# A change to a kernel

A Trainium2 kernel in Tile for eight cores. Each change is traced through the code before it is run; then its result is given, and at the end why.

## The inputs

From the reference program:

~~~python
D_MODEL = 2048
BATCH = 1
SEQ = 256
DEPTH = 2
CHUNK = 64
Q_BLOCK = 128
SB_HEADS = 6
SB_HEAD_DIM = 128
SB_WIDTH = SB_HEADS * SB_HEAD_DIM
SSM_WIDTH = D_MODEL // 4
SSM_GROUP = 16
SSM_GROUPS = SSM_WIDTH // SSM_GROUP
SSM_STATE = 64
DSA_HEADS = 6
DSA_HEAD_DIM = 128
DSA_WIDTH = DSA_HEADS * DSA_HEAD_DIM
IDX_HEADS = 16
IDX_DIM = 64
DSA_MAX_TOPK = 256
REL_BUCKETS = 32
REL_MAX_DIST = 128
D_MIX = SB_WIDTH + SSM_WIDTH + DSA_WIDTH
D_FF = 5504
CONV_WIDTH = 3
N_MOD = 6
LN_EPS = 1e-5
DEEPNORM_ALPHA = (2 * DEPTH) ** 0.25
DEEPNORM_BETA = (8 * DEPTH) ** -0.25
IN_SIZES = (SB_WIDTH, SB_WIDTH, SB_WIDTH, SSM_WIDTH, DSA_WIDTH, DSA_WIDTH, DSA_WIDTH,
            IDX_HEADS * IDX_DIM, IDX_DIM, IDX_HEADS)
IN_COLS = sum(IN_SIZES)
IN_SPLIT_POINTS = tuple(int(s) for s in np.cumsum(IN_SIZES)[:-1])
kernel_name = "hybrid_sb_s5_dsa_deepnorm_adaln_trunk"
~~~

The reference program's inputs, by name, type and shape, before any split over the cores:

~~~text
x: bfloat16 [1, 256, 2048]
c: bfloat16 [1, 2048]
w_ada: bfloat16 [2, 2048, 12288]
b_ada: bfloat16 [2, 12288]
w_in: bfloat16 [2, 2048, 6224]
w_out: bfloat16 [2, 2048, 2048]
ssm_a_re: bfloat16 [2, 32, 64]
ssm_a_im: bfloat16 [2, 32, 64]
ssm_log_dt: bfloat16 [2, 32]
ssm_b_re: bfloat16 [2, 32, 64, 16]
ssm_b_im: bfloat16 [2, 32, 64, 16]
ssm_c_re: bfloat16 [2, 32, 16, 64]
ssm_c_im: bfloat16 [2, 32, 16, 64]
ssm_d: bfloat16 [2, 32, 16]
w_glu: bfloat16 [2, 512, 512]
b_glu: bfloat16 [2, 512]
rel_bias: bfloat16 [32, 6]
ln1_g: bfloat16 [2, 2048]
ln1_b: bfloat16 [2, 2048]
w_up: bfloat16 [2, 2048, 11008]
conv_w: bfloat16 [2, 3, 11008]
conv_b: bfloat16 [2, 11008]
w_down: bfloat16 [2, 5504, 2048]
ln2_g: bfloat16 [2, 2048]
ln2_b: bfloat16 [2, 2048]
~~~

## The kernel

This version passes the check below. Parts that the changes do not touch are left out, as marked.

~~~python
import math
from itertools import islice
import ml_dtypes
import numpy as np
import concourse.bass as bass
from concourse import mybir
BF = mybir.dt.bfloat16
F32 = mybir.dt.float32
AF = mybir.ActivationFunctionType
OP = mybir.AluOpType
AX = mybir.AxisListType
SYNC = mybir.DependencyInfo(mybir.DependencyClass.Sync, mybir.DependencyReason.DATA)
P = 128
T = 256
D = 2048
KT = 16
NFF = 688
NEG = -1e30
ALPHA = 4.0 ** 0.25
SC = 128 ** -0.5
EPS = 1e-5
MAGIC = 12582912.0
CORE = ("core_a", "core_b", "hbm")
GROUPS = [list(range(8))]
Q_OFF = dict(sbq=0, sbk=768, sbv=1536, ssm=2304, dq=2816, dk=3584, dv=4352, iq=5120, ik=6144, iw=6208)
# ... lines 26 to 39 left out
def _bucket(rel):
    n = abs(rel)
    b = n if n < 8 else 8 + sum(n >= x for x in (12, 16, 23, 32, 46, 64, 91))
    return b + (16 if rel > 0 else 0)
def _consts():
# ... lines 45 to 56 left out
    tau = np.tile(np.arange(T, dtype=np.float32)[None], (P, 1))
# ... lines 58 to 80 left out
def kernel(tc, ins, outs):
# ... lines 82 to 89 left out
    def within(v, hi):
        return nc.s_assert_within(v, 0, hi, skip_runtime_bounds_check_because="the core index is in range(8)")
    head = within(pid - (pid >= 6) - (pid >= 7) * (pid - 6), 5)
    isx = pid >= 6
    bias_scr = nc.dram_tensor("bias_scr", [P, 511], BF)
    def coll(out, in_, stream, **pat):
        with tc.collective(replica_groups=GROUPS, shared_outs=[out], sems=1, stream=stream) as cc:
            inc = cc.remote_dma_broadcast_einops(out, in_, remote_sem=cc.sems[0], **pat)
            cc.wait_inc(cc.sems[0], inc, acquire=[out])
    with (
        tc.sbuf_pool(name="cst", bufs=1) as cst,
        tc.sbuf_pool(name="wts", bufs=1) as wp,
        tc.sbuf_pool(name="work", bufs=1) as wk,
        tc.psum_pool(name="ps", bufs=1) as psp,
        nc.allow_non_contiguous_dma(reason="small parameter loads"),
    ):
        def psum(shape=(P, 512), dtype=F32, tag="mm", name="psmm"):
            return psp.tile(list(shape), dtype, tag=tag, bufs=4 if tag == "mm" else 2, name=name)
        def ptr(shape, dtype=BF):
            return psp.tile(list(shape), dtype, tag="tr", bufs=2, name="pstr")
        def tt(o, a, b, op, eng=dve):
            eng.tensor_tensor(o, a, b, op)
        c16 = cst.tile([16, 128], BF, name="c16")
        sp.dma_start(out=c16[:], in_=ins["c"][0].rearrange("(k p) -> k p", p=128))
        rbc = cst.tile([32, 1], BF, name="rbc")
        pool.dma_start(out=rbc[:], in_=ins["rel_bias"][:, bass.ds(head, 1)])
        pc = cst.tile([P, 513], F32, name="pc")
        own = cst.tile([P, P], BF, name="own")
        cb = cst.tile([P, 1280], BF, name="cb")
        act.dma_start(out=cb[:], in_=cb_d[:, :])
        barow = cst.tile([12, 256], BF, name="barow")
        act.dma_start(out=barow[:], in_=ins["b_ada"][:, :].rearrange("l (m f) -> (l m) f", m=6)[:, bass.ds(pid * 256, 256)])
        ident, negu, negones = cb[:, 0:128], cb[:, 128:256], cb[:, 256:384]
        sbneg, onehot = cb[:, 384:768], cb[0:32, 768:1279]
        NB = 12
        chain = []
        def wdma(out, in_):
            i = sp.dma_start(out=out, in_=in_)
            if len(chain) >= 4:
                tc.add_manual_dep(i.ins, chain[-4].ins.name, SYNC, reason="bounded weight prefetch")
            chain.append(i)
        def cols(dst, src, off, n):
            parts = 4 if n >= 256 else 2
            kk = KT // parts
            for h in range(parts):
                wdma(dst[:, h * kk:(h + 1) * kk, :], src[h * kk * P:(h + 1) * kk * P, bass.ds(off, n)].rearrange("(k p) f -> p k f", p=P))
        def ld_ada(t, l, m):
            cols(t[:, :, 0:256], ins["w_ada"][l], pid * 256 + m * D, 256)
        def ld_win0(t, l):
            cols(t[:, :, 0:64], ins["w_in"][l], pid * 64 + Q_OFF["ssm"], 64)
            cols(t[:, :, 64:128], ins["w_in"][l], Q_OFF["ik"], 64)
        def ld_winq(t, l, half):
            for j, nm in enumerate((("dq", "dk"), ("sbq", "sbk"))[half]):
                base = Q_OFF[nm]
                off = pid * 128 + base + isx * (Q_OFF["iq"] + 128 * (2 * half + j) - base - 768) + (pid >= 7) * 384
                cols(t[:, :, 128 * j:128 * j + 128], ins["w_in"][l], within(off, 6208 - 128), 128)
        def ld_winv(t, l):
            cols(t[:, :, 0:128], ins["w_in"][l], head * 128 + Q_OFF["sbv"], 128)
            cols(t[:, :, 128:256], ins["w_in"][l], head * 128 + Q_OFF["dv"], 128)
            cols(t[:, :, 256:272], ins["w_in"][l], Q_OFF["iw"], 16)
        def ld_wout(t, l, i):
            f = t[:].rearrange("p k f -> p (k f)")
            if i == 0:
                wdma(out=f[:, 0:D], in_=ins["w_out"][l, bass.ds(head * 128, 128), :])
                wdma(out=f[:, D:2 * D], in_=ins["w_out"][l, bass.ds(head * 128 + 1280, 128), :])
            else:
                wdma(out=f[0:64, 0:D], in_=ins["w_out"][l, bass.ds(pid * 64 + 768, 64), :])
        def ld_wup(t, l, i):
            src = ins["w_up"][l]
            if i < 4:
                cols(t[:, :, 0:256], src, pid * NFF + (i // 2) * 256 + (i % 2) * 5504, 256)
            elif i == 4:
                cols(t[:, :, 0:128], src, pid * NFF + 512, 128)
                cols(t[:, :, 128:256], src, pid * NFF + 512 + 5504, 128)
            else:
                cols(t[:, :, 0:48], src, pid * NFF + 640, 48)
                cols(t[:, :, 48:112], src, pid * NFF + 6128, 64)
        def ld_wdn(t, l, i):
            f = t[:].rearrange("p k f -> p (k f)")
            src = ins["w_down"][l]
            for j in range(2):
                k = 2 * i + j
                n = P if k < 5 else 48
                wdma(out=f[0:n, j * D:(j + 1) * D], in_=src[k * P:k * P + n, :])
        dskb = cst.tile([64, 4], BF, name="dskb")
        wglu = cst.tile([64, 2, 8, 64], BF, name="wglu")
        flag, adm = pc[:, 0:1], pc[0:16, 1:513].rearrange("p (m t) -> p m t", m=2)
        lnrow = cst.tile([P, P], BF, name="lnrow")
        xob = cst.tile([P, 2, T], BF, name="xob")
        cwT = [None, None]
        allrows = [{}, {}]
        def ld_mix():
            sp.dma_start(out=own[:], in_=own_d[bass.ds(pid, 1), :, :].rearrange("o p f -> (o p) f"))
            sp.dma_start(out=pc[:], in_=pc_d[bass.ds(pid, 1), :, :].rearrange("o p f -> (o p) f"))
            sp.dma_start(out=dskb[:, 0:2], in_=ins["ssm_d"].rearrange("l g h -> (g h) l"))
            sp.dma_start(out=dskb[:, 2:4], in_=ins["b_glu"].rearrange("l f -> f l"))
            for l in range(2):
                sp.dma_start(out=wglu[:, l], in_=ins["w_glu"][l].rearrange("(r p) f -> p r f", p=64))
        def ld_ln(l):
            if l == 0:
                for t, nm in enumerate(("ln1_g", "ln1_b", "ln2_g", "ln2_b")):
                    sp.dma_start(out=lnrow[t * 32:(t + 1) * 32, :], in_=ins[nm][:, :].rearrange("l (k p) -> (l k) p", p=P))
                xv = ins["x"][0].rearrange("(m t) (q f) -> q m t f", m=2, q=8)
                for m in range(2):
                    sp.dma_start(out=xob[:, m, :], in_=xv[:, m, bass.ds(pid * 16, 16), :])
            for nm in ("ln1_g", "ln1_b", "ln2_g", "ln2_b"):
                t = cst.tile([P, T], BF, name=f"{nm}_{l}r")
                sp.dma_start(out=t[:], in_=bass.AP(ins[nm], l * D, [[T, 8], [0, 16], [1, T]]))
                allrows[l][nm] = t
        def ld_conv(l):
            cw = wk.tile([4, 11 * P], BF, tag=f"recv{l}", name=f"cw{l}")
            pool.memset(cw[:, 1328:1408], 0.0)
            for dst, off, n in ((0, 0, 640), (640, 5504, 640), (1280, 640, 48), (1344, 6144, 48)):
                sp.dma_start(out=cw[0:3, dst:dst + n], in_=ins["conv_w"][l][:, bass.ds(pid * NFF + off, n)])
                sp.dma_start(out=cw[3:4, dst:dst + n], in_=ins["conv_b"][l:l + 1, bass.ds(pid * NFF + off, n)])
            cwT[l] = cw
        hooks = {("win", 0, 3): (ld_mix,), ("wout", 0, 1): (lambda: ld_ln(0), lambda: ld_conv(0), lambda: ld_conv(1)), ("wup", 0, 5): (lambda: ld_ln(1),)}
        stream = []
        for l in range(2):
            if l == 0:
                stream += [(("ada", 0, m), ld_ada, (0, m)) for m in (0, 1)]
            stream += [(("win", l, 0), ld_win0, (l,)), (("win", l, 1), ld_winq, (l, 0)), (("win", l, 2), ld_winq, (l, 1)), (("win", l, 3), ld_winv, (l,))]
            stream += [(("ada", l, m), ld_ada, (l, m)) for m in (2, 3, 4, 5)]
            stream += [(("wout", l, i), ld_wout, (l, i)) for i in range(2)]
            if l == 0:
                stream += [(("ada", 1, m), ld_ada, (1, m)) for m in (0, 1)]
            stream += [(("wup", l, i), ld_wup, (l, i)) for i in range(6)]
            stream += [(("wdn", l, i), ld_wdn, (l, i)) for i in range(3)]
        W = {}
        pos = dict(next=0, done=0)
        def fill(limit=99):
            while pos["next"] < min(len(stream), pos["done"] + NB, limit):
                key, fn, args = stream[pos["next"]]
                W[key] = wp.tile([P, KT, 272], BF, tag="w", bufs=NB, name="w_" + "_".join(map(str, key)))
                fn(W[key], *args)
                for h in hooks.get(key, ()):
                    h()
                pos["next"] += 1
        def done(*key):
            assert stream[pos["done"]][0] == key, (stream[pos["done"]][0], key)
            pos["done"] += 1
            fill()
        fill(2)
        xin = [wk.tile([P, D], BF, tag=f"recv{m}", name=f"xin{m}") for m in range(2)]
        for m in range(2):
            wdma(xin[m][:], ins["x"][0, m * P:(m + 1) * P, :])
        fill()
        cf = cst.tile([P, 572], F32, name="cf")
        act.dma_start(out=cf[:], in_=cf_d[:, :])
        identf, bo, tau, sel16 = cf[:, 0:128], cf[:, 128:256], cf[:, 256:512], cf[:, 512:528]
        hmask, bmb, bmc = cf[:, 528:560].rearrange("p (r h) -> p r h", r=2), cf[:, 560:568], cf[0:64, 568:572]
        a_re = cst.tile([P, 4], BF, name="a_re")
        a_im = cst.tile([P, 4], BF, name="a_im")
        ldt = cst.tile([P, 4], BF, name="ldt")
        pool.dma_start(out=a_re[:], in_=ins["ssm_a_re"].rearrange("l (i g) p -> (g p) (l i)", i=2))
        pool.dma_start(out=a_im[:], in_=ins["ssm_a_im"].rearrange("l (i g) p -> (g p) (l i)", i=2))
        for g in range(2):
            src = ins["ssm_log_dt"]
            pool.dma_start(
                out=ldt[64 * g:64 * g + 64, :],
                in_=src[:, :].rearrange("l (i g) -> g (l i)", g=2)[g:g + 1, :].to_broadcast([64, 4]),
            )
        b_re = cst.tile([P, 4, 16], BF, name="b_re")
        b_im = cst.tile([P, 4, 16], BF, name="b_im")
        pool.dma_start(out=b_re[:], in_=ins["ssm_b_re"].rearrange("l (i g) p h -> (g p) (l i) h", i=2))
        pool.dma_start(out=b_im[:], in_=ins["ssm_b_im"].rearrange("l (i g) p h -> (g p) (l i) h", i=2))
        c_re = cst.tile([64, 2, 64], BF, name="c_re")
        c_im = cst.tile([64, 2, 64], BF, name="c_im")
        pool.dma_start(out=c_re[:], in_=ins["ssm_c_re"].rearrange("l g h p -> (g h) l p"))
        pool.dma_start(out=c_im[:], in_=ins["ssm_c_im"].rearrange("l g h p -> (g h) l p"))
        eps_t = cst.tile([P, 1], F32, name="eps_t")
        dve.memset(eps_t[:], EPS)
        mhalf = cst.tile([P, 1], F32, name="mhalf")
# ... lines 263 to 265 left out
        cond = cst.tile([P, KT], BF, name="cond")
        csg = cst.tile([P, KT], F32, name="csg")
# ... lines 268 to 273 left out
        ba = cst.tile([P, 2, 12], F32, name="ba")
        dve.tensor_copy(ba[:], bap[:])
        modn = {l: cst.tile([P, 6, KT], F32, name=f"modn{l}") for l in range(2)}
        def ada(l, ms, stream):
            n = len(ms)
            ps = ptr([P, n * 2], F32)
            for i, m in enumerate(ms):
                w = W["ada", l, m]
                for j in range(2):
                    for k in range(KT):
                        pe.matmul(ps[:, 2 * i + j:2 * i + j + 1], lhsT=w[:, k, j * P:(j + 1) * P], rhs=cond[:, k:k + 1],
                                  start=(k == 0), stop=(k == KT - 1))
                done("ada", l, m)
            loc = cst.tile([P, n, 2], F32, name=f"mloc{l}{ms[0]}")
            dve.tensor_tensor(
                loc[:], ps[:].rearrange("p (m j) -> p m j", j=2),
                ba[:, :, l * 6 + ms[0]:l * 6 + ms[0] + n].rearrange("p j m -> p m j"), OP.add)
            allm = cst.tile([P, 8, n * 2], F32, name=f"mall{l}{ms[0]}")
            coll(allm[:], loc[:].rearrange("p m j -> p (m j)"), stream, repeat="R p f -> S p R f")
            for i, m in enumerate(ms):
                dve.tensor_scalar(
                    modn[l][:, m, :].rearrange("p (r j) -> p r j", j=2), allm[:, :, 2 * i:2 * i + 2],
                    0.0 if m in (0, 3) else 1.0, None, OP.add)
        ada(0, [0, 1], "ada")
        u0 = [wk.tile([P, KT, P], BF, tag=f"ug{m}", name=f"u0{m}") for m in range(2)]
        xT = [wk.tile([P, KT, P], BF, tag=f"part{m}", name=f"xT{m}") for m in range(2)]
# ... lines 300 to 314 left out
        def ct(name, shape=(P, 4)):
            return cst.tile(list(shape), F32, name=name)
# ... lines 317 to 323 left out
        cosT = cst.tile([P, 4, T], BF, name="cosT")
        sinT = cst.tile([P, 4, T], BF, name="sinT")
        ab_re, ab_im = ct("s_abre"), ct("s_abim")
        TWO_PI = 6.2831845
        for li in range(4):
            ph = wk.tile([P, T], F32, tag=f"r{li % 2}", name="ph")
            dve.tensor_scalar(ph[:], tau, th[:, li:li + 1], None, OP.mult)
            for dst, one, shift in ((sinT, ab_im, 0.0), (cosT, ab_re, 0.25)):
                src = ph
                if shift:
                    src = wk.tile([P, T], F32, tag=f"sq{li % 2}", name="ph2")
                    dve.tensor_scalar(src[:], ph[:], shift, None, OP.add)
                rn = wk.tile([P, T], F32, tag=f"rl{li % 2}", name="rn")
# ... lines 337 to 356 left out
        bb = [cst.tile([P, 4, 16], F32, name=f"bb{r}") for r in range(2)]
        t16 = cst.tile([P, 4, 16], F32, name="t16")
# ... lines 359 to 366 left out
        bbT = cst.tile([64, 2, 2, 2, P], BF, name="bbT")
        cT = cst.tile([P, 2, 2, 3, 64], BF, name="cT")
        def ssm_setup(l):
            pb = ptr([64, 4, P])
            for r in range(2):
                bm = wk.tile([P, 2, 4, 16], BF, tag="bm", bufs=2, name="bm")
                for i in range(2):
                    tt(bm[:, i], bb[r][:, 2 * l + i, :].unsqueeze(1).to_broadcast([P, 4, 16]),
                       bmb[:, 4 * i:4 * i + 4].unsqueeze(2).to_broadcast([P, 4, 16]), OP.mult)
                    pe.transpose(pb[:, 2 * r + i, :], bm[:, i].rearrange("p g h -> p (g h)"), ident)
            dve.tensor_copy(bbT[:, l].rearrange("p r i f -> p (r i) f"), pb[:])
            pcx = ptr([P, 4, 64])
            for r, csrc in enumerate((c_re, c_im)):
                cm = wk.tile([64, 4, 64], BF, tag="cm", bufs=2, name="cm")
                tt(cm[:], csrc[:, l, :].unsqueeze(1).to_broadcast([64, 4, 64]),
                   bmc.unsqueeze(2).to_broadcast([64, 4, 64]), OP.mult)
                for i in range(2):
                    pe.transpose(pcx[:, 2 * r + i, :], cm[:, 2 * i:2 * i + 2, :].rearrange("p h f -> p (h f)"), ident[0:64, 0:64])
            dve.tensor_copy(cT[:, l, :, 0, :], pcx[:, 0:2, :])
            dve.tensor_scalar(cT[:, l, :, 1, :], pcx[:, 0:2, :], -1.0, None, OP.mult)
            dve.tensor_scalar(cT[:, l, :, 2, :], pcx[:, 2:4, :], -1.0, None, OP.mult)
        dsk = cst.tile([64, 4], F32, name="dsk")
# ... lines 389 to 391 left out
        for l in range(2):
            mt = cst.tile([P, 2, P], F32, name=f"magt{l}")
# ... lines 394 to 397 left out
        rbias = cst.tile([P, 2, T], BF, name="rbias")
        def bias_setup():
            rb32 = cst.tile([32, P], BF, name="rb32")
            dve.tensor_copy(rb32[:], rbc[:].to_broadcast([32, P]))
            bvp = psum()
            pe.matmul(bvp[:, 0:511], lhsT=rb32[:], rhs=onehot, start=True, stop=True)
            bv = wk.tile([P, 512], BF, tag="r0", name="bv")[:, 0:511]
            dve.tensor_copy(bv[:], bvp[:, 0:511])
            pool.dma_start(out=bias_scr[:, :], in_=bv[:])
            for qb in range(2):
                pool.dma_start(out=rbias[:, qb, :], in_=bass.AP(bias_scr, 255 - 128 * qb, [[510, P], [1, T]]))
        def conv_setup(l):
            pt = ptr([P, 11, 4])
            for i in range(11):
                pe.transpose(pt[:, i, :], cwT[l][:, i * P:(i + 1) * P], ident[0:4, 0:4])
            ctile = cst.tile([P, 11, 4], F32, name=f"cwT{l}")
            dve.tensor_copy(ctile[:], pt[:])
            dve.tensor_scalar(ctile[:, 5:10], ctile[:, 5:10], 0.5, None, OP.mult)
            dve.tensor_scalar(ctile[64:112, 10], ctile[64:112, 10], 0.5, None, OP.mult)
            cwT[l] = ctile
        lnT = cst.tile([P, 4, 2, KT], F32, name="lnT")
        def ln_setup():
            lnp = ptr([P, P])
            pe.transpose(lnp[:], lnrow[:], ident)
            dve.tensor_copy(lnT[:].rearrange("p t l k -> p (t l k)"), lnp[:])
        class U0:
            def __init__(self, t):
                self.t = t
            def natural(self, m):
                pass
            def rhs(self, k):
                return self.t[:, k, :]
            lhs = rhs
        class UG:
            def __init__(self, t):
                self.t = t
            def rhs(self, k):
                return self.t[:, :, (k % 2) * 8 + k // 2, :]
            def natural(self, m):
                self.n = wk.tile([P, KT, 8, 16], BF, tag=f"part{m}", name="unat")
                dve.tensor_copy(self.n[:].rearrange("p k r a -> p r k a"), self.t[:])
            def lhs(self, k):
                return self.n[:, (k % 2) * 8 + k // 2].rearrange("p r a -> p (r a)")
        def gate_rows(l, mod, name):
            g = wk.tile([P, 2, 8, 16], F32, tag="gexp", name="gexp")
            dve.tensor_copy(g[:], modn[l][:, mod, :].rearrange("p (q j) -> p j q", j=2).unsqueeze(3).to_broadcast([P, 2, 8, 16]))
            ps = psum([P, T])
            for j in range(2):
                pe.matmul(ps[:, j * P:(j + 1) * P], lhsT=g[:, j].rearrange("p q t -> p (q t)"), rhs=identf,
                          start=(j == 0), stop=(j == 1), skip_group_check=True)
            t = wk.tile([P, T], F32, tag=name, name=name)
            act.copy(t[:], ps[:])
            return t
        def mod_scale(l, sc_m, sh_m, gsl, bsl, name):
            s = wk.tile([P, KT], F32, tag="ms", bufs=2, name=f"s{name}")
            t = wk.tile([P, KT], F32, tag="mt", bufs=2, name=f"t{name}")
            sv = s[:].rearrange("p (j q) -> p j q", j=2)
            tv = t[:].rearrange("p (j q) -> p j q", j=2)
            nat = lambda ap: ap.rearrange("p (q j) -> p j q", j=2)
            sc, sh = nat(modn[l][:, sc_m, :]), nat(modn[l][:, sh_m, :])
            dve.tensor_tensor(sv, nat(gsl), sc, OP.mult)
            dve.tensor_tensor(tv, nat(bsl), sc, OP.mult)
            dve.tensor_tensor(tv, tv, sh, OP.add)
            return s, t
        mm = lambda o, a, b, st, sp_: pe.matmul(o, lhsT=a, rhs=b, start=st, stop=sp_, skip_group_check=True)
        W2 = lambda key, l, i, c0, n: W[key, l, i // 2][:].rearrange("p k f -> p (k f)")[:, (i % 2) * D + c0:(i % 2) * D + c0 + n]
        def proj(m, lhs_list, w, box):
            part = wk.tile([P, 8, T], BF, tag=f"part{m}", name=f"part{m}")
            n = len(lhs_list)
            pss = [psum() for _ in range(4)]
            for i, (lf, kk) in enumerate(lhs_list):
                if i < n - 2:
                    for q in range(4):
                        pe.matmul(pss[q][:], lhsT=lf, rhs=w(i, q * 512, 512)[0:kk, :], start=(i == 0), stop=False)
                    yield
            for q in range(4):
                for i in (n - 2, n - 1):
                    lf, kk = lhs_list[i]
                    pe.matmul(pss[q][:], lhsT=lf, rhs=w(i, q * 512, 512)[0:kk, :], start=(i == 0), stop=(i == n - 1))
                dst = part[:, 2 * q:2 * q + 2, :].rearrange("p b f -> p (b f)")
                if q % 2:
                    act.copy(dst, pss[q][:])
                else:
                    dve.tensor_copy(dst, pss[q][:])
            yield
            recv = wk.tile([P, 8, T], BF, tag=f"recv{m}", name=f"recv{m}")
            coll(recv[:], part[:], f"rs{m}", rearrange="R (S a) b c -> S (b a) R c")
            box["recv"] = recv
            yield
        def norm(m, box, gate, xa_m, s_t, t_t, grow, brow, last):
            recv = box["recv"]
            r = wk.tile([P, T], F32, tag=f"r{m}", name="r")
            st = wk.tile([P, 2], F32, tag="st", bufs=2, name="st")
            ps = psum([P, T])
            for R in range(8):
                pe.matmul(ps[:], lhsT=ident, rhs=recv[:, R, :], start=(R == 0), stop=(R == 7))
            dve.tensor_tensor(r[:], ps[:], gate[:], OP.mult)
            dve.scalar_tensor_tensor(r[:], xa_m, ALPHA, r[:], OP.mult, OP.add, accum_out=st[:, 0:1])
            sq = wk.tile([P, T], F32, tag=f"sq{m}", name="sq")
            act.activation(sq[:], r[:], AF.Square, accum_out=st[:, 1:2])
            yield
            pst = ptr([P, 2], F32)
            pe.matmul(pst[:], lhsT=bo, rhs=st[:], start=True, stop=True)
            sm = wk.tile([P, 4], F32, tag="sm", bufs=2, name="sm")
            dve.tensor_copy(sm[:, 0:2], pst[:])
            dve.scalar_tensor_tensor(sm[:, 2:3], sm[:, 0:1], sm[:, 0:1], sm[:, 1:2], OP.mult, OP.subtract)
            dve.tensor_scalar(sm[:, 3:4], sm[:, 2:3], -1.0, EPS, OP.mult, OP.add)
            pool.tensor_tensor(sm[:, 3:4], sm[:, 3:4], mhalf[:], OP.pow)
            if not last:
                nb = wk.tile([P, T], BF, tag=f"nb{m}", name="nb")
                dve.tensor_scalar(nb[:], r[:], sm[:, 0:1], sm[:, 3:4], OP.subtract, OP.mult)
                yield
                tp = ptr([P, 2, P])
                for j in range(2):
                    pe.transpose(tp[:, j, :], nb[:, j * P:(j + 1) * P], ident)
                um = wk.tile([P, KT, 16], F32, tag=f"sq{m}", name="um")
                tt(um[:], tp[:].rearrange("p j (q t) -> p (j q) t", q=8), s_t[:].unsqueeze(2).to_broadcast([P, KT, 16]), OP.mult)
                ub = wk.tile([P, KT, 16], BF, tag=f"ub{m}", name="ub")
                tt(ub[:], um[:], t_t[:].unsqueeze(2).to_broadcast([P, KT, 16]), OP.add)
                ug = wk.tile([P, 8, KT, 16], BF, tag=f"ug{m}", name="ug")
                coll(ug[:].rearrange("p r k t -> p r (k t)"), ub[:].rearrange("p k t -> p (k t)"), f"ag{m}", repeat="R p f -> S p R f")
                box["u"] = UG(ug)
                yield
                nx = wk.tile([P, T], F32, tag=f"xa{m}", bufs=2, name="xa")
                dve.tensor_scalar(nx[:], r[:], sm[:, 0:1], sm[:, 3:4], OP.subtract, OP.mult)
                tt(nx[:], nx[:], grow[:], OP.mult)
                tt(nx[:], nx[:], brow[:], OP.add)
                box["x"] = nx[:]
                yield
                return
            nf = wk.tile([P, T], F32, tag=f"sq{m}", name="nf")
            dve.tensor_scalar(nf[:], r[:], sm[:, 0:1], sm[:, 3:4], OP.subtract, OP.mult)
            tt(nf[:], nf[:], grow[:], OP.mult)
            yo = wk.tile([P, T], BF, tag=f"nb{m}", name="yo")
            tt(yo[:], nf[:], brow[:], OP.add)
            fin = wk.tile([P, 8, T], BF, tag=f"ug{m}", name="fin")
            coll(fin[:], yo[:], f"ag{m}", repeat="R p f -> S p R f")
            ov = outs[0][0].rearrange("(m r a) (q f) -> m q a r f", m=2, r=8, q=8)
            for q in range(8):
                (sp, act)[q % 2].dma_start(out=ov[m, q], in_=fin[q * 16:q * 16 + 16])
        xa = [xob[:, m, :] for m in range(2)]
        hf = lambda m: slice(m * P, (m + 1) * P)
        def step(g, n=1):
            for _ in range(n):
                next(g, None)
        def fin(*gs):
            gs = list(gs)
            while gs:
                for g in list(gs):
                    try:
                        next(g)
                    except StopIteration:
                        gs.remove(g)
        order = tc.manual_schedule(engines={mybir.EngineType.PE})
        order.__enter__()
        U = [U0(u0[0]), U0(u0[1])]
        prev = None
        for l in range(2):
            rows = allrows[l]
            us = wk.tile([64, T], BF, name="us")
            kx = wk.tile([P, T], BF, name="kx")
            tb = wk.tile([P, 4, T], BF, name="tb")
            vn = wk.tile([P, 2, 256], BF, name="vn")
            iw = wk.tile([P, 2, 16], BF, name="iw")
            sbo = wk.tile([P, T], BF, name="sbo")
            dso = wk.tile([P, T], BF, name="dso")
            so = wk.tile([64, T], BF, name="so")
            carry = []
            st8 = [dict(), dict()]
            def qblocks(m):
                pb = psum([P, 4, P])
                for b in range(4):
                    for k in range(KT):
                        pe.matmul(pb[:, b, :], lhsT=W["win", l, 1 + b // 2][:, k, P * (b % 2):P * (b % 2) + P], rhs=U[m].rhs(k),
                                  start=(k == 0), stop=(k == KT - 1))
                    if b < 3:
                        yield
                qs = wk.tile([P, 8, 4, 16], BF, tag="qs", bufs=2, name="qs")
                dve.tensor_copy(qs[:, :, 0:2], pb[:, 0:2].rearrange("p b (s a) -> p s b a", a=16))
                act.copy(qs[:, :, 2:4], pb[:, 2:4].rearrange("p b (s a) -> p s b a", a=16))
                qr = wk.tile([P, 8, 64], BF, tag="qr", bufs=2, name="qr")
# ... lines 579 to 583 left out
            def keys(m):
                p5 = psum([P, P])
                for k in range(KT):
                    pe.matmul(p5[:], lhsT=W["win", l, 0][:, k, 0:128], rhs=U[m].rhs(k), start=(k == 0), stop=(k == KT - 1))
                act.copy(us[:, hf(m)], p5[0:64, :])
                act.copy(kx[64:128, hf(m)], p5[64:128, :])
                dve.tensor_copy(kx[0:64, hf(m)], p5[64:128, :])
                yield
            def values(m):
                U[m].natural(m)
                pv = psum([P, 272])
                for k in range(KT):
                    pe.matmul(pv[:], lhsT=U[m].lhs(k), rhs=W["win", l, 3][:, k, :], start=(k == 0), stop=(k == KT - 1))
                act.copy(iw[:, m, :], pv[:, 256:272])
                act.copy(vn[:, m, :], pv[:, 0:256])
                yield
            def scores(m):
                n = P * (m + 1)
                pw = ptr([P, 16], F32)
                pe.matmul(pw[:], lhsT=own[:], rhs=iw[:, m, :], start=True, stop=True)
                wm = wk.tile([P, 2, 16], F32, tag="wm", bufs=2, name="wm")
                tt(wm[:], hmask, pw[:].unsqueeze(1).to_broadcast([P, 2, 16]), OP.mult)
                wsel = wk.tile([P, 2], F32, tag="wsel", bufs=2, name="wsel")
                dve.reduce_sum(wsel[:], wm[:], AX.X)
                selw = wk.tile([P, 2, 16], F32, tag="selw", bufs=2, name="selw")
# ... lines 609 to 611 left out
                for par in range(2):
                    ks = slice(64 * par, 64 * par + 64)
                    psx = psum([P, n])
                    for R in range(2):
                        pe.matmul(psx[64 * R:64 * R + 64, :], lhsT=qr[ks, 6 + R, :], rhs=kx[ks, 0:n], start=True, stop=True, skip_group_check=True)
                    t = wk.tile([P, n], F32, tag=f"rl{par}", name="rl")
                    if par:
# ... lines 619 to 622 left out
                yield
                sc_ps = psum([16, n], name="scps")
                for par in range(2):
                    pe.matmul(sc_ps[:], lhsT=selw[:, par, :], rhs=rl[par][:], start=(par == 0), stop=(par == 1))
                work = wk.tile([16, n], F32, tag="work", name="work")
                tt(work[:], sc_ps[:], adm[:, m, 0:n], OP.add)
                yield
                for _ in range(8):
                    m8 = wk.tile([16, 8], F32, tag="m8", bufs=2, name="m8")
# ... lines 632 to 634 left out
                nm = wk.tile([16, n], BF, tag="nm", name="nm")
                dve.tensor_scalar(nm[:], work[:], -2.5e38, NEG, OP.is_gt, OP.mult)
                nmask = wk.tile([P, n], BF, tag=f"nmask{m}", name="nmask")
# ... lines 638 to 640 left out
            def ssm(m):
                pbu = psum([P, 2, 2, P])
                for r in range(2):
                    for i in range(2):
                        mm(pbu[:, r, i, :], bbT[:, l, r, i, :], us[:, hf(m)], r + i == 0, r + i == 2)
                bu = wk.tile([P, 2, 2, P], BF, tag="bu", name="bu")
                act.copy(bu[:], pbu[:])
                yield
                cs, sn = cosT[:, 2 * l:2 * l + 2, hf(m)], sinT[:, 2 * l:2 * l + 2, hf(m)]
                st_ = lambda nm: wk.tile([P, 2, P], BF, tag=nm, name=nm)
                x1, x2, x3, x4 = st_("sx1"), st_("sx2"), st_("sx3"), st_("sx4")
                tt(x1[:], bu[:, 0], cs, OP.mult)
                tt(x2[:], bu[:, 1], sn, OP.mult)
                tt(x1[:], x1[:], x2[:], OP.add)
                tt(x3[:], bu[:, 1], cs, OP.mult)
                tt(x4[:], bu[:, 0], sn, OP.mult)
                tt(x3[:], x3[:], x4[:], OP.subtract)
                g = [wk.tile([P, 2, P], BF, tag=f"sg{r}", bufs=2, name="sg") for r in range(2)]
                for r, x in enumerate((x1, x3)):
                    if m:
                        c = wk.tile([P, 2], F32, tag="sc", bufs=2, name="sc")
                        tt(c[:], carry[r][:, :, P - 1], mag[:, 2 * l:2 * l + 2], OP.mult)
                        tt(x[:, :, 0], x[:, :, 0], c[:], OP.add)
                    dve.tensor_tensor_scan(g[r][:].rearrange("p i t -> p (i t)"), magt[l][:].rearrange("p i t -> p (i t)"),
                                           x[:].rearrange("p i t -> p (i t)"), 0.0, OP.mult, OP.add)
                    yield
                carry[:] = g
                h1, h2, h3, h4 = st_("sx2"), st_("sx4"), st_("sx1"), st_("sx3")
                tt(h1[:], g[0][:], cs, OP.mult)
                tt(h2[:], g[1][:], sn, OP.mult)
                tt(h3[:], g[0][:], sn, OP.mult)
                tt(h4[:], g[1][:], cs, OP.mult)
                yield
                yp = psum([64, P], name="yp")
                for i in range(2):
                    for t, v in ((h1, 0), (h2, 1), (h3, 2), (h4, 2)):
                        pe.matmul(yp[:], lhsT=cT[:, l, i, v, :], rhs=t[:, i, :], start=(i == 0 and t is h1), stop=(i == 1 and t is h4))
                ys = wk.tile([64, P], F32, tag="ys", name="ys")
                dve.scalar_tensor_tensor(ys[:], us[:, hf(m)], dsk[:, l:l + 1], yp[:], OP.mult, OP.add)
                y2 = wk.tile([64, P], F32, tag="y2", name="y2")
                act.activation(y2[:], ys[:], AF.Square)
                yield
                dve.tensor_scalar(y2[:], y2[:], 0.044715, 1.0, OP.mult, OP.add)
                tt(y2[:], y2[:], ys[:], OP.mult)
                act.activation(y2[:], y2[:], AF.Tanh, scale=0.7978845608028654)
                yield
                dve.tensor_scalar(y2[:], y2[:], 0.5, 0.5, OP.mult, OP.add)
                yg = wk.tile([64, P], BF, tag="yg", bufs=2, name="yg")
                tt(yg[:], y2[:], ys[:], OP.mult)
                yall = wk.tile([64, 8, P], BF, tag="yall", bufs=2, name="yall")
                coll(yall[:], yg[:], f"ssm{m}", repeat="R p f -> S p R f")
                yield
                gp = psum([64, P], name="gp")
                for R in range(8):
                    pe.matmul(gp[:], lhsT=wglu[:, l, R, :], rhs=yall[:, R, :], start=(R == 0), stop=(R == 7))
                sg = wk.tile([64, P], F32, tag="y2", name="sgl")
                act.activation(sg[:], gp[:], AF.Tanh, scale=0.5, bias=dsk[:, 2 + l:3 + l])
                dve.tensor_scalar(sg[:], sg[:], 0.5, 0.5, OP.mult, OP.add)
                tt(so[:, hf(m)], sg[:], yg[:], OP.mult)
                yield
            def stick(m):
                n = P * (m + 1)
                sbq, sbk = tb[:, 2, hf(m)], tb[:, 3, :]
                z = psum([P, n], tag="at")
                for kb in range(m + 1):
                    mm(z[:, hf(kb)], sbk[:, hf(kb)], sbq, kb == 0, False)
                mm(z[:], ident, sbneg[:, 0:128] if m == 0 else sbneg[:, 128:384], False, True)
                az = wk.tile([P, n], F32, tag="az", name="az")
                act.activation(az[:], z[:], AF.Abs)
                act.activation(az[:], az[:], AF.Exp, scale=-1.0)
                act.activation(az[:], az[:], AF.Ln, bias=1.0)
                spl = wk.tile([P, n], BF, tag="spl", name="spl")
                dve.scalar_tensor_tensor(spl[:], z[:], 0.0, az[:], OP.max, OP.add)
                yield
                mm(z[:], negu, spl[:], False, m == 0)
                if m:
                    mm(z[:, 0:128], negones, spl[:, 128:256], False, True)
                wt = wk.tile([P, n], BF, tag="wt", name="wt")
                act.activation(wt[:], z[:], AF.Exp)
                yield
                osb = psum([P, P])
                for kb in range(m + 1):
                    mm(osb[:], vn[:, kb, 0:128], wt[:, hf(kb)], kb == 0, kb == m)
                act.activation(sbo[:, hf(m)], osb[:], AF.Identity, scale=flag)
                yield
            def sparse(m):
                n = P * (m + 1)
                dq, dk = tb[:, 0, hf(m)], tb[:, 1, 0:n]
                lg = psum([P, n], tag="at")
                mm(lg[:], dq, dk, True, False)
                mm(lg[:], ident, rbias[:, m, 0:n], False, False)
                mm(lg[:], ident, st8[m]["nmask"][:], False, True)
                sx = wk.tile([P, 4], F32, tag="sx", bufs=2, name="sx")
                dve.reduce_max(sx[:, 0:1], lg[:], AX.X, negate=True)
                pn = wk.tile([P, n], BF, tag="pn", name="pn")
                act.activation(pn[:], lg[:], AF.Exp, bias=sx[:, 0:1], accum_out=sx[:, 1:2])
                dve.reciprocal(sx[:, 2:3], sx[:, 1:2])
                dve.tensor_scalar(pn[:], pn[:], sx[:, 2:3], flag, OP.mult, OP.mult)
                yield
                pT = ptr([P, n])
                for kb in range(m + 1):
                    pe.transpose(pT[:, hf(kb)], pn[:, hf(kb)], ident)
                pts = wk.tile([P, n], BF, tag="pts", name="pts")
                dve.tensor_copy(pts[:], pT[:])
                yield
                od = psum([P, P])
                for kb in range(m + 1):
                    mm(od[:], vn[:, kb, 128:256], pts[:, hf(kb)], kb == 0, kb == m)
                act.copy(dso[:, hf(m)], od[:])
                yield
            def outp(m, box):
                lst = [(sbo[:, hf(m)], P), (so[:, hf(m)], 64), (dso[:, hf(m)], P)]
                return proj(m, lst, lambda i, c0, n: W2("wout", l, (0, 2, 1)[i], c0, n), box)
            hT = wk.tile([P, 6, T], BF, tag="hT", name="hT")
            tails = wk.tile([P, 11, 2], F32, tag="tails", name="tails")
            dve.memset(tails[:], 0.0)
            def up(m, UF):
                def conv(key, col, i, np_):
                    ps = psum([P, P + 2])
                    for k in range(KT):
                        pe.matmul(ps[0:np_, 2:P + 2], lhsT=W["wup", l, key][:, k, col:col + np_], rhs=UF.rhs(k), start=(k == 0), stop=(k == KT - 1))
                    dve.tensor_copy(ps[0:np_, 0:2], tails[0:np_, i, :])
                    dst = wk.tile([P, P], F32, tag="cv", bufs=4, name="cv")
                    w = lambda j: cwT[l][0:np_, i, j:j + 1]
                    act.activation(dst[0:np_, :], ps[0:np_, 2:P + 2], AF.Identity, scale=w(2), bias=w(3))
                    dve.scalar_tensor_tensor(dst[0:np_, :], ps[0:np_, 1:P + 1], w(1), dst[0:np_, :], OP.mult, OP.add)
                    dve.scalar_tensor_tensor(dst[0:np_, :], ps[0:np_, 0:P], w(0), dst[0:np_, :], OP.mult, OP.add)
                    if m == 0:
                        act.copy(tails[0:np_, i, :], ps[0:np_, P:P + 2])
                    return dst
                for i in (5, 0, 1, 2, 3, 4):
                    np_ = P if i < 5 else 48
                    if i < 4:
                        cg = conv(2 * (i // 2), P * (i % 2), i, P)
                        cv = conv(2 * (i // 2) + 1, P * (i % 2), 5 + i, P)
                    elif i == 4:
                        cg, cv = conv(4, 0, 4, P), conv(4, P, 9, P)
                    else:
                        cg = conv(5, 0, 10, 112)
                        cv = wk.tile([P, P], F32, tag="cv", bufs=4, name="cvl")
                        dve.tensor_copy(cv[0:48, :], cg[64:112, :])
                    sg = wk.tile([P, P], F32, tag="sgf", bufs=2, name="sgf")
                    act.activation(sg[0:np_, :], cg[0:np_, :], AF.Tanh, scale=0.5)
                    dve.scalar_tensor_tensor(sg[0:np_, :], sg[0:np_, :], 1.0, cg[0:np_, :], OP.add, OP.mult)
                    tt(hT[0:np_, i, hf(m)], sg[0:np_, :], cv[0:np_, :], OP.mult)
                    yield
            def down(m, box):
                ks = (5, 0, 1, 2, 3, 4)
                lst = [(hT[0:(P if i < 5 else 48), i, hf(m)], P if i < 5 else 48) for i in ks]
                return proj(m, lst, lambda i, c0, n: W2("wdn", l, ks[i], c0, n), box)
            q = [qblocks(m) for m in range(2)]
            ix = [scores(m) for m in range(2)]
            sm_ = [ssm(m) for m in range(2)]
            sb = [stick(m) for m in range(2)]
            ds = [sparse(m) for m in range(2)]
            if l == 0:
                for b in range(2):
                    for m in range(2):
                        step(q[m], 2)
                ssm_setup(0)
                fin(keys(0))
                fin(keys(1))
                step(sm_[0], 4)
                bias_setup()
                fin(values(0))
                step(ix[0])
                fin(values(1))
                step(ix[0])
                step(sb[0])
                step(sm_[1], 1)
                fin(ix[0], islice(sm_[0], 3))
                step(ix[1], 2)
                step(sb[0], 2)
                step(sm_[1], 4)
                ln_setup()
                conv_setup(0)
                conv_setup(1)
                ssm_setup(1)
            else:
                step(q[0], 2)
                step(prev)
                step(q[0])
                step(prev)
                step(q[0])
                fin(keys(0))
                fin(prev)
                U[1] = box2[1]["u"]
                xa[1] = box2[1]["x"]
                fin(values(0))
                step(sm_[0], 4)
                step(sb[0])
                step(ix[0], 4)
                fin(q[1])
                fin(islice(ix[0], 2), islice(sm_[0], 3))
                fin(keys(1))
                fin(ix[0])
                step(sm_[1], 4)
                fin(values(1))
                step(sb[0], 2)
                step(sm_[0])
                step(ix[1], 2)
            for i in range(4):
                done("win", l, i)
            if l == 1:
                ada(l, [2, 3, 4, 5], "ada")
            fin(islice(ix[1], 2), islice(sm_[1], 3))
            step(sb[1])
            fin(islice(ix[1], 1), sm_[0])
            fin(islice(ix[1], 3), ds[0])
            box1 = [dict(act=True), {}]
            box2 = [{}, {}]
            fin(outp(0, box1[0]))
            step(sb[1], 2)
            fin(ix[1])
            if l == 0:
                ada(l, [2, 3, 4, 5], "ada")
            gate_m = gate_rows(l, 2, "gate_m")
            gate_f = gate_rows(l, 5, "gate_f")
            s1, t1 = mod_scale(l, 4, 3, lnT[:, 0, l, :], lnT[:, 1, l, :], "f")
            ln1 = [norm(m, box1[m], gate_m, xa[m], s1, t1, rows["ln1_g"], rows["ln1_b"], False) for m in range(2)]
            fin(ln1[0])
            fin(sm_[1])
            fin(ds[1])
            fin(outp(1, box1[1]))
            done("wout", l, 0)
            done("wout", l, 1)
            u0_ = up(0, box1[0]["u"])
            step(u0_, 2)
            step(ln1[1])
            step(u0_, 1)
            step(ln1[1])
            step(u0_, 1)
            fin(ln1[1])
            fin(u0_)
            xa = [box1[0]["x"], box1[1]["x"]]
            fin(down(0, box2[0]))
            if l == 0:
                ada(1, [0, 1], "ada")
                s2, t2 = mod_scale(1, 1, 0, lnT[:, 2, 0, :], lnT[:, 3, 0, :], "m")
            else:
                s2 = t2 = None
            ln2 = [norm(m, box2[m], gate_f, xa[m], s2, t2, rows["ln2_g"], rows["ln2_b"], l == 1) for m in range(2)]
            u1_ = up(1, box1[1]["u"])
            step(u1_, 2)
            step(ln2[0])
            step(u1_, 1)
            step(ln2[0])
            step(u1_, 1)
            fin(ln2[0])
            fin(u1_)
            for i in range(6):
                done("wup", l, i)
            fin(down(1, box2[1]))
            for i in range(3):
                done("wdn", l, i)
            if l == 0:
                U = [box2[0]["u"], None]
                xa = [box2[0]["x"], None]
                prev = ln2[1]
            else:
                fin(ln2[1])
        order.__exit__(None, None, None)
~~~

## The check

Each version is built for the chip and then run in the instruction-level simulator with its race detector on. The run must end, and the outputs must be finite and agree with the reference within bounds. A version can fail by a data race, a semaphore race, a deadlock, NaN or inf, wrong values, a read of memory that it has not written, or a refusal by the build. The simulator fills memory that was never written with NaN and refuses most reads of bytes that still belong to an earlier tile. Tile gives a tile its slot at its first write; tiles of one tag take their slots in the order in which the code first writes them, while other ready work may be reordered; a deadlock over slots is found when the kernel is built. The race detector takes semaphore waits and drains, with what follows from them, as order. Queue order serves between TensorE's matmuls and transposes, except in the row-tile case below; on another engine it does not order a compute instruction's write after an earlier compute instruction's read, whatever the distance. It also counts as data races, when nothing orders them, two engines on one PSUM bank and 32-partition quadrant, reads included; two matmuls from different row tiles of one tiling mode into one bank and quadrant; and two Pool instructions in which different Q7 cores both read or both write the same 16 partitions, the cores being counted from each operand's start partition. A wait on an engine's compute instruction covers its earlier compute instructions. Most reads of SBUF or PSUM bytes last written under another tensor's name are refused, padding included.

## Change 1, to the kernel above

~~~diff
--- before.py
+++ after.py
@@ -208,7 +208,7 @@
         for l in range(2):
             if l == 0:
                 stream += [(("ada", 0, m), ld_ada, (0, m)) for m in (0, 1)]
-            stream += [(("win", l, 0), ld_win0, (l,)), (("win", l, 1), ld_winq, (l, 0)), (("win", l, 2), ld_winq, (l, 1)), (("win", l, 3), ld_winv, (l,))]
+            stream += [(("win", l, 1), ld_winq, (l, 0)), (("win", l, 2), ld_winq, (l, 1)), (("win", l, 0), ld_win0, (l,)), (("win", l, 3), ld_winv, (l,))]
             stream += [(("ada", l, m), ld_ada, (l, m)) for m in (2, 3, 4, 5)]
             stream += [(("wout", l, i), ld_wout, (l, i)) for i in range(2)]
             if l == 0:
@@ -488,7 +488,7 @@
             recv = box["recv"]
             r = wk.tile([P, T], F32, tag=f"r{m}", name="r")
             st = wk.tile([P, 2], F32, tag="st", bufs=2, name="st")
-            ps = psum([P, T])
+            ps = psum([P, T], tag="at")
             for R in range(8):
                 pe.matmul(ps[:], lhsT=ident, rhs=recv[:, R, :], start=(R == 0), stop=(R == 7))
             dve.tensor_tensor(r[:], ps[:], gate[:], OP.mult)
@@ -793,29 +793,49 @@
             sm_ = [ssm(m) for m in range(2)]
             sb = [stick(m) for m in range(2)]
             ds = [sparse(m) for m in range(2)]
+            box1 = [{}, {}]
+            nbox2 = [{}, {}]
             if l == 0:
-                for b in range(2):
-                    for m in range(2):
-                        step(q[m], 2)
+                fin(q[0])
                 ssm_setup(0)
                 fin(keys(0))
+                step(sm_[0])
+                fin(q[1])
                 fin(keys(1))
-                step(sm_[0], 4)
-                bias_setup()
+                step(sm_[0], 3)
                 fin(values(0))
                 step(ix[0])
+                bias_setup()
+                step(sb[0])
+                step(ix[0])
                 fin(values(1))
-                step(ix[0])
-                step(sb[0])
-                step(sm_[1], 1)
-                fin(ix[0], islice(sm_[0], 3))
+                step(sm_[1])
+                step(ix[0], 9)
+                step(sm_[0], 2)
+                step(sb[0], 2)
                 step(ix[1], 2)
-                step(sb[0], 2)
-                step(sm_[1], 4)
+                step(sm_[0])
+                step(sm_[1], 3)
+                for i in (1, 2, 0, 3):
+                    done("win", l, i)
+                ada(l, [2, 3, 4, 5], "ada")
+                step(sm_[1])
+                ssm_setup(1)
+                step(ds[0])
+                step(ix[1], 9)
+                step(sm_[1], 2)
+                step(ds[0])
+                fin(sm_[0])
+                fin(ds[0])
+                fin(outp(0, box1[0]))
+                step(sb[1], 3)
+                fin(sm_[1])
                 ln_setup()
                 conv_setup(0)
                 conv_setup(1)
-                ssm_setup(1)
+                gate_m = gate_rows(l, 2, "gate_m")
+                gate_f = gate_rows(l, 5, "gate_f")
+                s1, t1 = mod_scale(l, 4, 3, lnT[:, 0, l, :], lnT[:, 1, l, :], "f")
             else:
                 step(q[0], 2)
                 step(prev)
@@ -826,42 +846,42 @@
                 fin(prev)
                 U[1] = box2[1]["u"]
                 xa[1] = box2[1]["x"]
+                step(sm_[0])
                 fin(values(0))
-                step(sm_[0], 4)
+                step(sm_[0], 3)
                 step(sb[0])
-                step(ix[0], 4)
+                step(ix[0], 11)
                 fin(q[1])
-                fin(islice(ix[0], 2), islice(sm_[0], 3))
+                step(sm_[0], 3)
+                step(sb[0], 2)
                 fin(keys(1))
-                fin(ix[0])
-                step(sm_[1], 4)
+                step(sm_[1])
                 fin(values(1))
-                step(sb[0], 2)
-                step(sm_[0])
-                step(ix[1], 2)
-            for i in range(4):
-                done("win", l, i)
-            if l == 1:
+                step(ds[0])
+                step(ix[1])
+                fin(sm_[0])
+                step(ix[1])
+                step(sm_[1], 3)
+                step(ds[0])
+                step(ix[1], 9)
+                for i in (1, 2, 0, 3):
+                    done("win", l, i)
                 ada(l, [2, 3, 4, 5], "ada")
-            fin(islice(ix[1], 2), islice(sm_[1], 3))
-            step(sb[1])
-            fin(islice(ix[1], 1), sm_[0])
-            fin(islice(ix[1], 3), ds[0])
-            box1 = [dict(act=True), {}]
-            box2 = [{}, {}]
-            fin(outp(0, box1[0]))
-            step(sb[1], 2)
-            fin(ix[1])
-            if l == 0:
-                ada(l, [2, 3, 4, 5], "ada")
-            gate_m = gate_rows(l, 2, "gate_m")
-            gate_f = gate_rows(l, 5, "gate_f")
-            s1, t1 = mod_scale(l, 4, 3, lnT[:, 0, l, :], lnT[:, 1, l, :], "f")
+                step(sm_[1], 3)
+                fin(ds[0])
+                fin(outp(0, box1[0]))
+                step(sb[1], 3)
+                gate_m = gate_rows(l, 2, "gate_m")
+                fin(sm_[1])
+                gate_f = gate_rows(l, 5, "gate_f")
+                s1, t1 = mod_scale(l, 4, 3, lnT[:, 0, l, :], lnT[:, 1, l, :], "f")
             ln1 = [norm(m, box1[m], gate_m, xa[m], s1, t1, rows["ln1_g"], rows["ln1_b"], False) for m in range(2)]
+            fin(ds[1])
+            o1 = outp(1, box1[1])
+            step(o1)
+            step(ln1[0])
+            fin(o1)
             fin(ln1[0])
-            fin(sm_[1])
-            fin(ds[1])
-            fin(outp(1, box1[1]))
             done("wout", l, 0)
             done("wout", l, 1)
             u0_ = up(0, box1[0]["u"])
@@ -873,13 +893,13 @@
             fin(ln1[1])
             fin(u0_)
             xa = [box1[0]["x"], box1[1]["x"]]
-            fin(down(0, box2[0]))
+            fin(down(0, nbox2[0]))
             if l == 0:
                 ada(1, [0, 1], "ada")
                 s2, t2 = mod_scale(1, 1, 0, lnT[:, 2, 0, :], lnT[:, 3, 0, :], "m")
             else:
                 s2 = t2 = None
-            ln2 = [norm(m, box2[m], gate_f, xa[m], s2, t2, rows["ln2_g"], rows["ln2_b"], l == 1) for m in range(2)]
+            ln2 = [norm(m, nbox2[m], gate_f, xa[m], s2, t2, rows["ln2_g"], rows["ln2_b"], l == 1) for m in range(2)]
             u1_ = up(1, box1[1]["u"])
             step(u1_, 2)
             step(ln2[0])
@@ -890,10 +910,11 @@
             fin(u1_)
             for i in range(6):
                 done("wup", l, i)
-            fin(down(1, box2[1]))
+            fin(down(1, nbox2[1]))
             for i in range(3):
                 done("wdn", l, i)
             if l == 0:
+                box2 = nbox2
                 U = [box2[0]["u"], None]
                 xa = [box2[0]["x"], None]
                 prev = ln2[1]
~~~

### Trace

1. Hunks in order.
- Stream: `("win", l, 1)`, `("win", l, 2)` now precede `("win", l, 0)`. Touches tag `w` (12 slots) and the weight DMA chain.
- `norm`: `ps = psum([P, T], tag="at")`, so the eight-matmul sum leaves `mm` (4 banks) for `at` (2 banks).
- Layer 0 schedule rewritten: `q[0]` whole before `q[1]`, `ada` earlier, `outp(0, box1[0])` before `conv_setup`, gates after it. Touches `recv0`, `part0`, `sx*`, `y2`, `work`, `at`.
- Layer 1 schedule rewritten likewise.
- `o1 = outp(1, box1[1])` is interleaved with `ln1[0]`: all four `mm` banks are held across a `norm` step.
- `nbox2` replaces `box2` inside a layer; `box2 = nbox2` at the end of layer 0.

2. Stream order. `done` asserts `stream[pos["done"]][0] == key`. The stream now starts ada 0, ada 1, win 1, win 2, win 0, win 3, ada 2..5, wout 0, wout 1. Both branches call `for i in (1, 2, 0, 3): done("win", l, i)` and only then `ada(l, [2, 3, 4, 5], "ada")`, whose `done` keys follow. wout, (layer 0: ada 1 0/1,) wup, wdn: in layer 0 the stream has ada 1 before wup, and `ada(1, [0, 1])` runs before `done("wup", ...)`. The keys match.

3. Are weights released before their last use? In layer 0, q[0], q[1], keys and values for both m all come before the win `done` calls. In layer 1, q[0] gets 2+1+1 steps, as before, `fin(q[1])` and both keys and values precede too. Index 12 needs one finished tile, and ada 0/1 provide it. The hook on `("win", 0, 3)` stays at index 5 and that on `("wout", 0, 1)` at index 11, inside the first fill of 12. wup 0 is index 14, filled at the first win `done`. The chain waits on the DMA four back, all in stream order; none needs a later PE instruction than the one its slot needs.

4. `recv0` is the sharp question. `ld_conv(0)` writes `cw0` under `tag=f"recv{l}"`, bufs=1, and `conv_setup(0)` reads it. The new order puts `fin(outp(0, box1[0]))`, with `coll(recv[:], part[:], "rs0", ...)`, ahead of `conv_setup(0)`. So the tag order is xin0, cw0, recv0, and recv0 cannot have its slot until cw0's transposes are done, which are later in the fixed PE order. Is there a cycle?
PE work after the collective and before the transposes: `step(sb[1], 3)` (z, spl, wt, vn), the last step of `sm_[1]` (wglu, yall), `ln_setup` (lnrow). None reads recv0. The first reader is `norm`'s `rhs=recv[:, R, :]`, after both `conv_setup` calls.
The collective yall for m=1 was written in step 7 of `sm_[1]`, reached before `outp(0)`. Only PE is under `manual_schedule`, so ready work on other engines may pass the waiting collective. It waits for 11 transposes and ends; a delay, not a cycle. The remote side names `shared_outs=[out]` as every other collective does, and recv1's follows `conv_setup(1)` in code.

5. Did `conv_setup` lose its source? `cwT[0]` is still the cw tile at that call, and its bytes cannot be replaced by recv0 before the release. The converted `ctile` is made before `up`.

6. ssm step counts. Yields: 1 bu, 2 and 3 scans, 4 h, 5 yp, 6 tanh, 7 collective, 8 so. With single `sx1..sx4`, it is enough that step 2 of `sm_[1]` follows step 5 of `sm_[0]`; it must follow step 4, in which `carry[:] = g` comes.
Layer 0: sm_[0] 1+3=4, sm_[1] 1, sm_[0] 6, then 7, then sm_[1] 3 more =4, then 5, then 7, fin(sm_[0]), fin(sm_[1]).
Layer 1: sm_[0] 1+3+3=7, sm_[1] 1, fin(sm_[0]), then 3, 3, fin.
Both orders satisfy it. `bu` of m=1 is written after m=0's reads in step 2. Tag `y2` in layer 0 goes y2[0], y2[1], sgl[0], sgl[1]; y2[1]'s last reader `yg` is in step 7, before sgl[0] in `fin(sm_[0])`. `ys` m=1 (step 5) follows `yg` m=0 (step 7). `yg` and `yall` have two slots for two values of m.

7. First step of `sm_[0]` before `keys(1)`: it reads `us[:, hf(0)]`, written by keys(0), and `bbT[:, 0]` from `ssm_setup(0)`. In layer 1 `bbT[:, 1]` comes from `ssm_setup(1)`, kept in layer 0. Closed.

8. scores gets 11 steps: 1+1+9 for ix[0] in layer 0, 11 at once in layer 1, 2+9 for ix[1] in layer 0 and 1+1+9 in layer 1. Visible: one yield after psx, one after `work`, then a loop of 8 whose body is partly left out, then nmask, whose last lines are left out. If the loop yields each trip, 2+8+1 = 11 reaches the end; no yield in the loop needs fewer. The assignment of `st8[m]["nmask"]` is unseen and not guessed at. Tags: `rl0`/`rl1` and `work` of ix[0] are finished before ix[1] starts; `bias_setup` between ix[0]'s two first steps uses r0 and an `mm` bank only.

9. sparse inputs. `rbias` comes from `bias_setup` before `step(ds[0])`. `vn[:, 0]` from values(0). For `ds[1]`, values(1), q[1] and ix[1] precede. `outp(0)` reads sbo (sb[0] has 1+2 steps, all three), so (`fin(sm_[0])`), dso (`fin(ds[0])`): all in code before it, in both layers. For `outp(1)`, `step(sb[1], 3)`, `fin(sm_[1])` and `fin(ds[1])` precede it.

10. `at` banks. Holders across a yield: z only, between stick steps 1 and 2. In layer 0, z0 is held until `step(sb[0], 2)`, before any lg or norm ps. z1 opens and closes in one `step(sb[1], 3)`. In layer 1, z0 opens after `fin(prev)`, so prev's norm tile is past. lg is read out within one step. At most one held tile plus one new: two slots suffice. The norm group has `start=(R == 0)` in a bank of its own; the Trainium skill says first_mm clears the whole bank's bits, which harms nothing else there.

11. `o1` interleave. outp has n=3, so `step(o1)` runs i=0 for four q and yields holding 4 `mm` banks. `step(ln1[0])` runs matmuls in `at`, DVE ops, Square, then yields; it takes no `mm` bank. With the old tag this would have starved; the second hunk removes that. `fin(o1)` drains the four. The next norm step takes `tr`, unheld by others.

12. Names. `box1` is made before both branches. Layer 1 reads `box2[1]["u"]` after `fin(prev)`; prev was built with `nbox2[1]`, and `box2 = nbox2` makes these one dict. The rebinding of nbox2 in layer 1 leaves box2 alone. `s1, t1` in layer 0 come after `ln_setup` and `ada` 2..5; `gate_m` of layer 1 waits for layer 0's ln1 readers, `gate_f` for prev's, both earlier in PE order. `rows` are filled by hooks before `ln1` is built. Generators of layer 0 that close over `l` and `tb` are all run out before layer 1, as counted above; `norm` takes its values as arguments.

13. Part tags. part0 of `outp(0)` replaces xT0 or unat0; values(0) is past. part1 follows values(1). ug0 for ln1[0] follows every use of U[0]. No new SBUF tile is added, so no space sum is needed.

14. Weighing. No stale name, no missing producer and no slot cycle appeared. The riskiest new access is the collective into `recv0` while `cw0` still holds the slot; `pe.transpose(pt[:, i, :], cwT[l][:, i * P:(i + 1) * P], ident[0:4, 0:4])`, which depends on nothing that the collective gives, closes it. What remains open is a hidden yield count in scores and how the builder queues a waiting collective. A pass is expected; a deadlock at recv0 would be the likeliest miss.

Verdict before the run: it passes the check (chance of passing: 80 in 100).

### Result

The version passed the check.

## Why change 1 passed

A near version deadlocked:

~~~text
concourse.bass_interp.DeadlockException: Deadlock detected!
Tile tails_2351 (needed by I-2352, InstMemset from kernel.py::756) is waiting for a slot of tag 'tails' (without tag= or offset=, a tile's tag is its name) of pool 'work' (bufs=1); all of that tag's slots are held by tails_558.
Tile recv0_1860 (needed by I-1861, InstRemoteDMABroadcastHostgenTriggerAnt from kernel.py::96) is waiting for a slot of tag 'recv0' (without tag= or offset=, a tile's tag is its name) of pool 'work' (bufs=1); all of that tag's slots are held by recv0_1321.
[cut]
~~~

From that version to this one:

~~~diff
--- before.py
+++ after.py
@@ -489,5 +489,5 @@
             r = wk.tile([P, T], F32, tag=f"r{m}", name="r")
             st = wk.tile([P, 2], F32, tag="st", bufs=2, name="st")
-            ps = psum([P, T])
+            ps = psum([P, T], tag="at")
             for R in range(8):
                 pe.matmul(ps[:], lhsT=ident, rhs=recv[:, R, :], start=(R == 0), stop=(R == 7))
~~~

The place most easily broken is the new interleaving `step(o1)`, `step(ln1[0])`, `fin(o1)`. `proj` makes `pss = [psum() for _ in range(4)]`; with the three operands of `outp`, the first step issues i = 0 for all four q and yields. All four slots of tag `mm` are then held until the copies in `fin(o1)`.

`step(ln1[0])` opens another PSUM tile, and PE order is fixed by `manual_schedule`. With `ps = psum([P, T], tag="at")` it takes one of two `at` slots: the `z` and `lg` tiles before it are fully read, so it drains and PE reaches `fin(o1)`.

The near version differs only in that tag. Its `ps` would be a fifth `mm` tile, needing a slot freed only after matmuls later in the same PE order: a cycle. The printed part of the message does not name `mm`; the two waits it shows follow from that cycle. `recv0_1321` is never released because `norm`'s matmuls read it, so `recv0_1860` waits. `tails_558` is held by layer 0's `up`, so layer 1's `tails_2351` waits.

The rule, from the code and the check's statement on slots, is that a tile waits for a free slot of its tag. The starting kernel also had `norm` on `mm`; there `fin(ln1[0])` ended before `fin(outp(1, box1[1]))` began.

On a chip. No chip run of this version is shown, and a pass in the simulator leaves that open.

The trace in hindsight. The forecast was right, and step 11 decided it: four `mm` banks held by `step(o1)`, and "With the old tag this would have starved". The near run deadlocks as that says. Step 10's count of `at` holders completes the argument.

One step is false, harmlessly. Step 8 says `bias_setup` "uses r0 and an `mm` bank only"; it also writes `rb32`, `bias_scr` and `rbias`.

Step 14 ranks `recv0` against `cw0` as the riskiest access; step 4's closing of it holds, but the narrower margin was step 11's. The message's `recv0` is a different pair, `recv0_1321` and `recv0_1860`.

Step 8 rested on left-out lines of `scores`. The pass settles that `nmask` is ready in time and that the waiting `recv0` collective causes no cycle.

To carry over. When a generator that keeps every slot of a PSUM tag across a yield is interleaved with another under a fixed PE order, count the slots of each tag the other one opens before the first is drained.
